# A change to a kernel

A Trainium2 kernel in Tile. Each change is traced through the code before it is run; then its result is given, and at the end why.

## The inputs

From the reference program:

~~~python
D_MODEL = 1024
BATCH = 1
SEQ = 512
DEPTH = 2
DEC_BATCH = 1
DEC_SEQ = 32
PAST_LEN = 128
CHUNK = 64
N_MIXERS = 2
N_CONV = (DEPTH + 1) // 2
N_ATTN = DEPTH // 2
N_HEADS = 8
HEAD_DIM = 64
V_DIM = 2 * HEAD_DIM
D_FF = 2816
CONV_WIDTH = 31
CONV_STATE = CONV_WIDTH - 1
Q_BLOCK = 128
EPS = 1e-6
FFN_RES = 0.5
kernel_name = "streaming_conformer_diffattn_hybrid"
_first_inputs = setup_inputs
~~~

The reference program's inputs, by name, type and shape:

~~~text
x_prompt: float32 [1, 512, 1024]
x_sample: float32 [1, 32, 1024]
cache_k: float32 [1, 1, 128, 16, 64]
cache_v: float32 [1, 1, 128, 8, 128]
state_conv: float32 [1, 1, 30, 1024]
ffn1_norm: float32 [2, 1024]
ffn1_w_gate: float32 [2, 1024, 2816]
ffn1_w_up: float32 [2, 1024, 2816]
ffn1_w_down: float32 [2, 2816, 1024]
mix_norm: float32 [2, 1024]
ffn2_norm: float32 [2, 1024]
ffn2_w_gate: float32 [2, 1024, 2816]
ffn2_w_up: float32 [2, 1024, 2816]
ffn2_w_down: float32 [2, 2816, 1024]
conv_w_pw1: float32 [1, 1024, 2048]
conv_b_pw1: float32 [1, 2048]
conv_w_dw: float32 [1, 31, 1024]
conv_b_dw: float32 [1, 1024]
conv_ln_g: float32 [1, 1024]
conv_ln_b: float32 [1, 1024]
conv_w_pw2: float32 [1, 1024, 1024]
conv_b_pw2: float32 [1, 1024]
attn_w_qkv: float32 [1, 1024, 3072]
attn_lambda_q1: float32 [1, 64]
attn_lambda_k1: float32 [1, 64]
attn_lambda_q2: float32 [1, 64]
attn_lambda_k2: float32 [1, 64]
attn_subln: float32 [1, 128]
attn_w_o: float32 [1, 1024, 1024]
final_norm: float32 [1024]
~~~

## The kernel

This version passes the check below.

~~~python
import math
from contextlib import ExitStack
import concourse.bass as bass
import concourse.tile as tile
from concourse import mybir
from concourse._compat import with_exitstack
from concourse.masks import make_identity
F32 = mybir.dt.float32
F32R = mybir.dt.float32r
AF = mybir.ActivationFunctionType
ALU = mybir.AluOpType
AX = mybir.AxisListType
P = 128
NPR = 512
NSM = 32
T = NPR + NSM
HT = T // 2
DM = 1024
KD = DM // P
DFF = 2816
KF = DFF // P
NH = 8
PAST = 128
CW = 31
ST = CW - 1
UE = ST + NPR + ST + NSM
EPS = 1e-6
LI = 0.8 - 0.6 * math.exp(-0.3)
BIG = -float(2.0 ** 100)
DCH = (8, 7, 7)
V_F1 = 0
V_MIX = 16
V_F2 = 32
V_FIN = 48
V_BPW1 = 56
V_BDW = 72
V_LNG = 80
V_LNB = 88
V_BPW2 = 96
V_SUB = 104
V_LAM = 105
V_DW = 109
V_BDX = V_DW + KD * CW
V_N = V_BDX + 4 * KD
SCHED = {
    False: dict(s=((3, 6, 10), (7, 10, 14), (12, 16, 20), (18, 22, 27)), vt=13, pv=31, sm=(5, 8, 12, 17),
                n=((22, 24), (34, 36)), f=(0, 0, 0), w=(4, 4, 4)),
    True: dict(s=((3, 5, 8), (6, 9, 12), (10, 13, 16), (14, 17, 20)), vt=10, pv=22, sm=(5, 7, 9, 13),
               n=((16, 18), (23, 24)), f=(0, 0, 0), w=(4, 4, 4)),
}
D_T = (0, 1, 2, 3)
P_T = (4, 5, 6, 7)
NU = (NPR + 2 * 32) // 4
NX = NU + 8
NJ = 9
@with_exitstack
def trunk_kernel(ctx, tc, xT, ckT, cv, stT, stP, wtp, vec, gu0, dn0, pw1, pw2, gu1, dn1,
                 gu2, dn2, qkv, wo, gu3, dn3, yT, kT, vT, cpT, csT):
    nc = tc.nc
    const = ctx.enter_context(tc.tile_pool(name="const", bufs=1))
    xp = ctx.enter_context(tc.tile_pool(name="xp", bufs=1))
    wraw = ctx.enter_context(tc.tile_pool(name="wraw", bufs=3))
    wsp = ctx.enter_context(tc.tile_pool(name="wsp", bufs=3))
    tp = ctx.enter_context(tc.tile_pool(name="tp", bufs=2))
    def f32(t):
        return t.bitcast(F32)
    def halves(t):
        return t.rearrange("p (a n) -> p a n", a=2)
    vecs = const.tile([P, V_N], F32, name="vecs")
    ident = const.tile([P, P], F32, name="ident")
    ones_d = const.tile([P, P], F32, name="ones_d")
    ones_e = const.tile([P, P], F32, name="ones_e")
    one_1 = const.tile([64, P], F32, name="one_1")
    eps_t = const.tile([P, 1], F32, name="eps_t")
    ones_m = const.tile([P, P], F32, name="ones_m")
    sel = const.tile([P, 64], F32, name="sel")
    neglam = const.tile([P, 1], F32, name="neglam")
    lamcol = const.tile([P, 1], F32, name="lamcol")
    subc = const.tile([P, 1], F32, name="subc")
    lprod = const.tile([64, 2], F32, name="lprod")
    lexp = const.tile([P, 2], F32, name="lexp")
    x = [xp.tile([P, T], F32, name=f"x{k}") for k in range(KD)]
    def vcol(c):
        return vecs[:, c:c + 1]
    chunks = []
    def add_rows(ap):
        for m in range(ap.shape[0]):
            chunks.append((ap[m], ap.shape[2]))
    def add_down(ap):
        for o in range(KD):
            c = 0
            for n in DCH:
                chunks.append((ap[o, :, c * P:(c + n) * P], n * P))
                c += n
    for g, d, mid in ((gu0, dn0, (pw1, pw2)), (gu1, dn1, ()), (gu2, dn2, (qkv, wo)), (gu3, dn3, ())):
        add_rows(g)
        add_down(d)
        for w in mid:
            add_rows(w)
    WMAX = 1024
    RAWB, LOOK = 3, 2
    raw_t, spl_t = {}, {}
    pos = {"load": 0, "split": 0, "get": 0}
    def w_load():
        i = pos["load"]
        if i >= len(chunks):
            return
        ap, n = chunks[i]
        t = wraw.tile([P, WMAX], F32, tag="wr", name="wr")
        nc.sync.dma_start(out=t[:, :n], in_=ap)
        raw_t[i] = t
        pos["load"] += 1
    def w_split():
        i = pos["split"]
        if i >= len(chunks):
            return
        n = chunks[i][1]
        r = raw_t.pop(i)
        hi = wsp.tile([P, WMAX], F32R, tag="whi", name="whi")
        lo = wsp.tile([P, WMAX], F32R, tag="wlo", name="wlo")
        nc.scalar.activation(out=hi[:, :n], in_=r[:, :n], func=AF.Copy)
        nc.vector.tensor_tensor(out=lo[:, :n], in0=r[:, :n], in1=f32(hi[:, :n]), op=ALU.subtract)
        spl_t[i] = (hi, lo)
        pos["split"] += 1
        w_load()
    def w_ahead(i):
        while pos["split"] <= min(i, len(chunks) - 1):
            w_split()
    def w_get(look=LOOK):
        i = pos["get"]
        pos["get"] += 1
        w_ahead(i + look)
        return spl_t.pop(i)
    def mm3(ps, w, c, xh, xl, first, last):
        hi, lo = w
        a = c * P
        wh, wl = hi[:, a:a + P], lo[:, a:a + P]
        for s in range(2):
            nc.tensor.matmul(out=ps[:, s, :HT], lhsT=wh, rhs=xh[:, s * HT:(s + 1) * HT],
                             start=first, stop=False)
        for s in range(2):
            nc.tensor.matmul(out=ps[:, s, :HT], lhsT=wh, rhs=xl[:, s * HT:(s + 1) * HT],
                             start=False, stop=False)
        for s in range(2):
            nc.tensor.matmul(out=ps[:, s, :HT], lhsT=wl, rhs=xh[:, s * HT:(s + 1) * HT],
                             start=False, stop=last)
    def pv(ps):
        return ps[:, :, :HT]
    xh, xl = {}, {}
    nst = {}
    def norm_tile(k, gc, split=True, sq=True):
        if split:
            h = xp.tile([P, T], F32R, tag=f"xh{k}", name=f"xh{k}")
            l = xp.tile([P, T], F32R, tag=f"xl{k}", name=f"xl{k}")
            nc.scalar.activation(out=h, in_=x[k], func=AF.Copy, scale=vcol(gc + k))
            nc.vector.scalar_tensor_tensor(out=l, in0=x[k], scalar=vcol(gc + k), in1=f32(h),
                                           op0=ALU.mult, op1=ALU.subtract)
            xh[k], xl[k] = h, l
        if sq:
            norm_sq(k)
    def norm_sq(k):
        if k == 0:
            nst["acc"] = tp.tile([P, T], F32, tag="acc", name="acc", bufs=1)
            nc.scalar.activation(out=nst["acc"], in_=x[k], func=AF.Square)
        else:
            sq = tp.tile([P, T], F32, tag="sq", name="sq", bufs=1)
            nc.scalar.activation(out=sq, in_=x[k], func=AF.Square)
            nc.vector.tensor_tensor(out=nst["acc"], in0=nst["acc"], in1=sq, op=ALU.add)
    def bcast_sum(ps, lhs, src, n=T):
        if n == T:
            for s in range(2):
                nc.tensor.matmul(out=ps[:, s, :HT], lhsT=lhs, rhs=src[:, s * HT:(s + 1) * HT],
                                 start=True, stop=True)
        else:
            nc.tensor.matmul(out=ps, lhsT=lhs, rhs=src, start=True, stop=True)
    def norm_fin(ps, table=AF.Silu):
        bcast_sum(ps, ones_d, nst["acc"])
        r = tp.tile([P, T], F32, tag="r", name="r", bufs=1)
        nc.scalar.activation(out=halves(r), in_=pv(ps), func=AF.Sqrt, bias=eps_t)
        if table is not None:
            nc.scalar.preload_act_table(table)
        nc.vector.reciprocal(out=r, in_=r)
        nst["r"] = r
    def split(src, h, l):
        nc.scalar.activation(out=h, in_=src, func=AF.Copy)
        nc.vector.tensor_tensor(out=l, in0=src, in1=f32(h), op=ALU.subtract)
    def proj(ps, w, last=None):
        for k in range(KD):
            mm3(ps, w, k, xh[k], xl[k], k == 0, k == KD - 1)
    def ffn(alloc, done, first=False):
        with tc.tile_pool(name="hp", bufs=1) as hp:
            hh, hl = [], []
            for m in range(KF):
                pg = alloc()
                w = w_get()
                if m == 0 and first:
                    for k in range(KD):
                        norm_sq(k)
                proj(pg, w)
                if m == 0 and not first:
                    norm_fin(alloc())
                pu = alloc()
                w = w_get()
                proj(pu, w)
                if m == 0 and first:
                    norm_fin(alloc())
                r = halves(nst["r"])
                g = tp.tile([P, T], F32, tag="g", name="g")
                u = tp.tile([P, T], F32, tag="u", name="u")
                nc.vector.tensor_tensor(out=halves(g), in0=pv(pg), in1=r, op=ALU.mult)
                nc.scalar.activation(out=g, in_=g, func=AF.Silu)
                nc.vector.tensor_tensor(out=halves(u), in0=pv(pu), in1=r, op=ALU.mult)
                nc.vector.tensor_tensor(out=g, in0=g, in1=u, op=ALU.mult)
                h = hp.tile([P, T], F32R, name=f"hh{m}")
                l = hp.tile([P, T], F32R, name=f"hl{m}")
                split(g, h, l)
                hh.append(h)
                hl.append(l)
            for o in range(KD):
                ps = alloc()
                k = 0
                for n in DCH:
                    w = w_get()
                    for c in range(n):
                        mm3(ps, w, c, hh[k], hl[k], k == 0, k == KF - 1)
                        k += 1
                nc.vector.scalar_tensor_tensor(out=halves(x[o]), in0=pv(ps), scalar=0.5, in1=halves(x[o]),
                                               op0=ALU.mult, op1=ALU.add)
                done(o)
    def conv(alloc, next_gc):
        with tc.tile_pool(name="cp", bufs=1) as cp, \
             tc.tile_pool(name="dp", bufs=1, space=bass.MemoryType.DRAM) as dp:
            conv_body(alloc, next_gc, cp, dp)
    def conv_body(alloc, next_gc, cp, dp):
        NO = UE - ST
        taps = []
        u_t, c_t, x_t = {}, {}, {}
        wt = {}
        wtn = [0]
        def ct(tag, shape, dt=F32, bufs=1):
            return cp.tile(shape, dt, tag=tag, name=tag, bufs=bufs)
        def wt_load():
            i = wtn[0]
            if i < 4 * len(P_T):
                t = ct("wt", [P, NJ * P], bufs=4)
                nc.sync.dma_start(out=t, in_=wtp[i])
                wt[i] = t
                wtn[0] += 1
        def pop(n):
            for _ in range(min(n, len(taps))):
                taps.pop(0)()
        def queue_taps(j):
            e = u_t[j]
            acc = []
            def tap(t):
                if t == 0:
                    acc.extend((ct(f"c{j}", [P, NO]), ct(f"d{j}", [P, NO])))
                    c_t[j] = acc[0]
                a = acc[t % 2]
                wcol = vcol(V_DW + j * CW + t)
                if t == 0:
                    nc.scalar.activation(out=a, in_=e[:, t:t + NO], func=AF.Identity, scale=wcol, bias=vcol(V_BDW + j))
                elif t == 1:
                    nc.scalar.activation(out=a, in_=e[:, t:t + NO], func=AF.Copy, scale=wcol)
                else:
                    nc.vector.scalar_tensor_tensor(out=a, in0=e[:, t:t + NO], scalar=wcol, in1=a,
                                                   op0=ALU.mult, op1=ALU.add)
            tap(0)
            tap(1)
            for t in range(2, CW):
                taps.append(lambda t=t: tap(t))
            taps.append(lambda: nc.vector.tensor_tensor(out=acc[0], in0=acc[0], in1=acc[1], op=ALU.add))
        def segs(j, dst):
            c = c_t[j]
            if j in D_T:
                return [(dst[:, 0:NPR], c[:, 0:NPR]), (dst[:, NPR:T], c[:, NPR + ST:NO])]
            out = []
            for d0, d1, n0, n1 in ((0, NPR, 0, 128), (NPR, T, 136, 144)):
                out.append((dst[:, d0:d1].rearrange("q (n p) -> q n p", p=4),
                            c[:, :, n0:n1].rearrange("q p n -> q n p")))
            return out
        def pw1_pair(j, first):
            pg = alloc()
            proj(pg, w_get())
            if first:
                norm_fin(alloc(), AF.Sigmoid)
            r = halves(nst["r"])
            a = tp.tile([P, T], F32, tag="u", name="a")
            g = tp.tile([P, T], F32, tag="g", name="g")
            nc.vector.tensor_tensor(out=halves(g), in0=pv(pg), in1=r, op=ALU.mult)
            nc.scalar.activation(out=g, in_=g, func=AF.Sigmoid, bias=vcol(V_BPW1 + KD + j))
            pop(5)
            pa = alloc()
            proj(pa, w_get())
            nc.vector.tensor_tensor(out=halves(a), in0=pv(pa), in1=r, op=ALU.mult)
            if j in D_T:
                e = ct(f"u{j}", [P, UE])
                nc.gpsimd.memset(e[:, 0:ST], 0.0)
                nc.gpsimd.dma_start(out=e[:, ST + NPR:2 * ST + NPR], in_=stT[:, j, :])
                for d0, s0, n in ((ST, 0, NPR), (2 * ST + NPR, NPR, NSM)):
                    nc.vector.scalar_tensor_tensor(out=e[:, d0:d0 + n], in0=a[:, s0:s0 + n],
                                                   scalar=vcol(V_BPW1 + j), in1=g[:, s0:s0 + n],
                                                   op0=ALU.add, op1=ALU.mult)
                nc.gpsimd.dma_start(out=cpT[:, j, :], in_=e[:, NPR:NPR + ST])
                nc.gpsimd.dma_start(out=csT[:, j, :], in_=e[:, UE - ST:UE])
                u_t[j] = e
                queue_taps(j)
            else:
                e = ct(f"u{j}", [P, 4, NU])
                nc.gpsimd.dma_start(out=e[:, :, 128:136], in_=stP[:, j])
                for d0, s0, n in ((0, 0, 128), (136, NPR, 8)):
                    nc.vector.scalar_tensor_tensor(out=e[:, :, d0:d0 + n].rearrange("q s n -> q n s"),
                                                   in0=a[:, s0:s0 + 4 * n].rearrange("q (n s) -> q n s", s=4),
                                                   scalar=vcol(V_BPW1 + j),
                                                   in1=g[:, s0:s0 + 4 * n].rearrange("q (n s) -> q n s", s=4),
                                                   op0=ALU.add, op1=ALU.mult)
                d = dp.tile([4, 4, 32, NU], F32, tag="du", name="du", bufs=2)
                for q in range(4):
                    nc.sync.dma_start(out=d[q].rearrange("s c n -> c s n"), in_=e[32 * q:32 * q + 32])
                xt = ct("X", [P, 4, NX], bufs=3)
                nc.gpsimd.memset(xt[:, :, 0:8], 0.0)
                nc.sync.dma_start(out=xt[:, :, 8:NX], in_=d.rearrange("g s c n -> (s c) g n"))
                x_t[j] = xt
                cs = ct("cs", [P, 64], bufs=2)
                for z, n0 in ((0, 120), (32, 136)):
                    nc.gpsimd.tensor_copy(out=cs[:, z:z + 32].rearrange("q (n s) -> q n s", s=4),
                                          in_=e[:, :, n0:n0 + 8].rearrange("q s n -> q n s"))
                nc.gpsimd.dma_start(out=cpT[:, j, :], in_=cs[:, 2:32])
                nc.gpsimd.dma_start(out=csT[:, j, :], in_=cs[:, 34:64])
            pop(5)
        def pconv(j):
            ps = alloc()
            xt = x_t.pop(j)
            cv_sb = ct("cvP", [P, 4, NU], bufs=2)
            b = 4 * P_T.index(j)
            for q in range(4):
                o = ps[:, q % 2, (q // 2) * 256:(q // 2) * 256 + NU]
                w = wt.pop(b + q)
                for t in range(NJ):
                    nc.tensor.matmul(out=o, lhsT=w[:, t * P:(t + 1) * P], rhs=xt[:, q, t:t + NU],
                                     start=t == 0, stop=t == NJ - 1)
                wt_load()
            for q in range(4):
                o = ps[:, q % 2, (q // 2) * 256:(q // 2) * 256 + NU]
                nc.scalar.activation(out=cv_sb[:, q, :], in_=o, func=AF.Identity, bias=vcol(V_BDX + 4 * j + q))
            d = dp.tile([4, 4, 32, NU], F32, tag="dc", name="dc", bufs=2)
            nc.sync.dma_start(out=d.rearrange("g p c n -> (p c) g n"), in_=cv_sb)
            c = ct(f"c{j}", [P, 4, NU])
            for q in range(4):
                nc.sync.dma_start(out=c[32 * q:32 * q + 32], in_=d[q].rearrange("p c n -> c p n"))
            c_t[j] = c
        dtl = {}
        mu = ct("mu", [P, T])
        sde = ct("sde", [P, T])
        sqe = ct("sqe", [P, T])
        def center(j, eng):
            t = ct(f"d{j}", [P, T])
            for (o, i_), (m, _) in zip(segs(j, t), segs(j, mu)):
                eng.tensor_tensor(out=o, in0=i_, in1=m, op=ALU.subtract)
            dtl[j] = t
        def square(j, accum):
            t = dtl[j]
            q = ct("sqc", [P, T], bufs=2)
            nc.scalar.activation(out=q, in_=t, func=AF.Square)
            if accum == 0:
                nc.gpsimd.tensor_copy(out=sde, in_=t)
                nc.gpsimd.tensor_copy(out=sqe, in_=q)
            elif accum == 1:
                nc.gpsimd.tensor_tensor(out=sde, in0=sde, in1=t, op=ALU.add)
                nc.gpsimd.tensor_tensor(out=sqe, in0=sqe, in1=q, op=ALU.add)
            return q
        def acc_mm(ps, src, first, last):
            for s in range(2):
                nc.tensor.matmul(out=ps[:, s, :HT], lhsT=ones_d, rhs=src[:, s * HT:(s + 1) * HT],
                                 start=first, stop=last)
        for _ in range(4):
            wt_load()
        csum = ct("csum", [P, T])
        for j in range(KD):
            pw1_pair(j, j == 0)
            if j == P_T[2]:
                pconv(P_T[0])
                pop(10)
        while len(taps) > 2 * (CW - 1):
            pop(1)
        for n, j in enumerate(D_T[:2]):
            for o, i_ in segs(j, csum):
                if n == 0:
                    nc.gpsimd.tensor_copy(out=o, in_=i_)
                else:
                    nc.gpsimd.tensor_tensor(out=o, in0=o, in1=i_, op=ALU.add)
        pconv(P_T[1])
        pop(12)
        pm = alloc()
        for s in range(2):
            nc.tensor.matmul(out=pm[:, s, :HT], lhsT=ones_m, rhs=csum[:, s * HT:(s + 1) * HT], start=True, stop=True)
        nc.scalar.activation(out=halves(mu), in_=pv(pm), func=AF.Copy)
        center(D_T[0], nc.gpsimd)
        center(D_T[1], nc.gpsimd)
        center(P_T[0], nc.gpsimd)
        while len(taps) > CW - 1:
            pop(1)
        pconv(P_T[2])
        square(D_T[0], 0)
        square(D_T[1], 1)
        center(D_T[2], nc.gpsimd)
        center(P_T[1], nc.gpsimd)
        pop(12)
        pconv(P_T[3])
        square(P_T[0], 1)
        square(D_T[2], 1)
        square(P_T[1], 1)
        pop(len(taps))
        late = (P_T[2], D_T[3], P_T[3])
        pd = alloc()
        pq = alloc()
        for n, j in enumerate(late):
            center(j, nc.vector)
            q = square(j, 2)
            if n == 1:
                acc_mm(pd, sde, False, False)
                acc_mm(pq, sqe, False, False)
            acc_mm(pd, dtl[j], n == 0, n == len(late) - 1)
            acc_mm(pq, q, n == 0, n == len(late) - 1)
        d2 = ct("csum", [P, T])
        rs = ct("mu", [P, T])
        nb = ct("sde", [P, T])
        nc.scalar.activation(out=halves(d2), in_=pv(pd), func=AF.Square)
        nc.scalar.preload_act_table(AF.Sqrt)
        nc.vector.tensor_tensor(out=halves(rs), in0=pv(pq), in1=halves(d2), op=ALU.subtract)
        nc.scalar.activation(out=rs, in_=rs, func=AF.Sqrt, bias=eps_t)
        nc.scalar.preload_act_table(AF.Silu)
        nc.vector.reciprocal(out=rs, in_=rs)
        nc.vector.scalar_tensor_tensor(out=halves(nb), in0=pv(pd), scalar=-1.0, in1=halves(rs),
                                       op0=ALU.mult, op1=ALU.mult)
        yh, yl = [], []
        def y_lo(j):
            l = ct(f"c{j}", [P, T], F32R)
            nc.vector.tensor_tensor(out=l, in0=dtl[j], in1=f32(yh[j]), op=ALU.subtract)
            yl.append(l)
        for j in range(KD):
            t = dtl[j]
            nc.vector.tensor_tensor(out=t, in0=t, in1=rs, op=ALU.mult)
            nc.vector.tensor_tensor(out=t, in0=t, in1=nb, op=ALU.add)
            if j:
                y_lo(j - 1)
            nc.scalar.activation(out=t, in_=t, func=AF.Silu, scale=vcol(V_LNG + j), bias=vcol(V_LNB + j))
            h = ct(f"u{j}", [P, T], F32R)
            nc.scalar.activation(out=h, in_=t, func=AF.Copy)
            yh.append(h)
        y_lo(KD - 1)
        pss = [alloc() for _ in range(4)]
        for k in range(KD):
            if k % 2 == 0:
                w = w_get()
            for q in range(4):
                mm3(pss[q], w, (k % 2) * 4 + q, yh[k], yl[k], k == 0, k == KD - 1)
        def fin(o, ps):
            nc.vector.scalar_tensor_tensor(out=halves(x[o]), in0=pv(ps), scalar=vcol(V_BPW2 + o),
                                           in1=halves(x[o]), op0=ALU.add, op1=ALU.add)
        for o in range(4):
            fin(o, pss[o])
        for o in range(4):
            norm_tile(o, next_gc)
        for o in range(4, KD):
            ps = alloc()
            w = w_get()
            for k in range(KD):
                mm3(ps, w, k, yh[k], yl[k], k == 0, k == KD - 1)
            fin(o, ps)
            norm_tile(o, next_gc)
    def attn(mm, at, done):
        with tc.tile_pool(name="ap", bufs=1) as ap:
            attn_body(mm, at, done, ap)
    def attn_body(mm, at, done, ap):
        sc = 0.125
        st = {}
        oh, ol = {}, {}
        def A(tag, shape, dt=F32, bufs=1):
            return ap.tile(shape, dt, tag=tag, name=tag, bufs=bufs)
        pl = at()
        nc.vector.tensor_tensor(out=lprod[:, 0:1], in0=vecs[0:64, V_LAM:V_LAM + 1],
                                in1=vecs[0:64, V_LAM + 1:V_LAM + 2], op=ALU.mult)
        nc.vector.tensor_tensor(out=lprod[:, 1:2], in0=vecs[0:64, V_LAM + 2:V_LAM + 3],
                                in1=vecs[0:64, V_LAM + 3:V_LAM + 4], op=ALU.mult)
        nc.tensor.matmul(out=pl[:, 0:2], lhsT=one_1, rhs=lprod, start=True, stop=True)
        nc.scalar.activation(out=lexp, in_=pl[:, 0:2], func=AF.Exp)
        nc.vector.scalar_tensor_tensor(out=neglam, in0=lexp[:, 1:2], scalar=-LI, in1=lexp[:, 0:1],
                                       op0=ALU.add, op1=ALU.subtract)
        nc.vector.memset(lamcol, 1.0)
        for p0 in (32, 96):
            nc.vector.tensor_copy(out=lamcol[p0:p0 + 32, :], in_=neglam[p0:p0 + 32, :])
        nc.vector.tensor_scalar(out=subc, in0=vcol(V_SUB), scalar1=1.0 - LI, scalar2=None, op0=ALU.mult)
        ck = A("ck", [P, NH * PAST])
        cvt = A("cv", [P, NH * P])
        nc.gpsimd.dma_start(out=ck, in_=ckT)
        nc.gpsimd.dma_start(out=cvt, in_=cv)
        def fin_q(h):
            ps = st.pop(("m", h, 0))
            qf = tp.tile([P, T], F32, tag="g", name="qf")
            nc.vector.tensor_tensor(out=halves(qf), in0=pv(ps), in1=halves(nst["r"]), op=ALU.mult)
            qh, ql = A("qh", [P, NPR], F32R, 2), A("ql", [P, NPR], F32R, 2)
            split(qf[:, :NPR], qh, ql)
            qz = A("qz", [P, 64], F32, 2)
            nc.gpsimd.memset(qz, 0.0)
            nc.gpsimd.tensor_copy(out=qz[0:64, 0:32], in_=qf[0:64, NPR:T])
            nc.gpsimd.tensor_copy(out=qz[64:128, 32:64], in_=qf[64:128, NPR:T])
            st[h] = {"qh": qh, "ql": ql, "qz": qz}
        def fin_k(h):
            ps = st.pop(("m", h, 1))
            kf = tp.tile([P, T], F32, tag="u", name="kf")
            nc.vector.tensor_tensor(out=halves(kf), in0=pv(ps), in1=halves(nst["r"]), op=ALU.mult)
            nc.gpsimd.dma_start(out=kT[:, h, :], in_=kf)
            kh, kl = A("kh", [P, NPR], F32R, 2), A("kl", [P, NPR], F32R, 2)
            split(kf[:, :NPR], kh, kl)
            ks = A("ks", [P, NSM], F32, 2)
            nc.gpsimd.tensor_copy(out=ks, in_=kf[:, NPR:T])
            st[h].update(ks=ks, kh=kh, kl=kl)
        def fin_v(h):
            ps = st.pop(("m", h, 2))
            vf = tp.tile([P, T], F32, tag="g", name="vf")
            nc.vector.tensor_tensor(out=halves(vf), in0=pv(ps), in1=halves(nst["r"]), op=ALU.mult)
            nc.gpsimd.dma_start(out=vT[:, h, :], in_=vf)
            st[h]["vf"] = vf
        def vtrans(h):
            d = st[h]
            p = at()
            for i in range(4):
                nc.tensor.transpose(p[:, i * P:(i + 1) * P], d["vf"][:, i * P:(i + 1) * P], ident)
            vh, vl = A("vh", [P, NPR], F32R, 2), A("vl", [P, NPR], F32R, 2)
            split(p, vh, vl)
            p2 = at()
            nc.tensor.transpose(p2[0:NSM, 0:P], d["vf"][:, NPR:T], ident)
            vs = A("vs", [P, P], F32, 2)
            nc.scalar.activation(out=vs[0:NSM, :], in_=p2[0:NSM, 0:P], func=AF.Copy)
            d.update(vh=vh, vl=vl, vs=vs)
        def small(tag):
            return tp.tile([P, 2], F32, tag=tag, name=tag, bufs=3)
        def sm_a(srcs, n, e):
            m = len(srcs)
            mx, nm, sm = small("mx"), small("nm"), small("sm")
            for c, p in enumerate(srcs):
                nc.vector.reduce_max(out=mx[:, c:c + 1], in_=p, axis=AX.X)
            nc.vector.tensor_scalar(out=nm[:, :m], in0=mx[:, :m], scalar1=-sc, scalar2=None, op0=ALU.mult)
            for c, p in enumerate(srcs):
                nc.scalar.activation(out=e[c][:, :n], in_=p, func=AF.Exp, scale=sc,
                                     bias=nm[:, c:c + 1], accum_out=sm[:, c:c + 1])
            return sm
        def s_a(h, i):
            d = st[h]
            n = P * (i + 1)
            p = [at(), at()]
            for c in range(2):
                pr = slice(c * 64, c * 64 + 64)
                qs = slice(i * P, i * P + P)
                for z, (a, b) in enumerate((("qh", "kh"), ("qh", "kl"), ("ql", "kh"))):
                    nc.tensor.matmul(out=p[c][:, :n], lhsT=d[a][pr, qs], rhs=d[b][pr, :n],
                                     start=z == 0, stop=z == 2)
                nc.vector.memset(p[c][0:64, n - 64:n], BIG)
            e = [A(f"e{c}", [P, 512], F32, 2) for c in range(2)]
            sm = sm_a([p[0][:, :n], p[1][:, :n]], n, e)
            d["s", i] = (e, sm)
        def s_b(h, i):
            d = st[h]
            n = P * (i + 1)
            e, sm = d.pop(("s", i))
            cf = small("cf")
            nc.vector.reciprocal(out=cf, in_=sm)
            nc.vector.tensor_tensor(out=cf[:, 1:2], in0=cf[:, 1:2], in1=neglam, op=ALU.mult)
            nc.scalar.activation(out=e[1][:, :n], in_=e[1][:, :n], func=AF.Copy, scale=cf[:, 1:2])
            nc.vector.scalar_tensor_tensor(out=e[0][:, :n], in0=e[0][:, :n], scalar=cf[:, 0:1], in1=e[1][:, :n],
                                           op0=ALU.mult, op1=ALU.add)
            d["a", i] = e[0]
        def atr(h, i):
            d = st[h]
            a = d.pop(("a", i))
            n = i + 1
            p = at()
            for kb in range(n):
                nc.tensor.transpose(p[:, kb * P:(kb + 1) * P], a[:, kb * P:(kb + 1) * P], ident)
            if i == 0:
                d["aT"] = [A(f"aT{z}", [P, 4 * 416], F32R) for z in range(2)]
            src = p[:, :n * P].rearrange("q (b n) -> q b n", n=P)
            th, tl = [t.rearrange("q (x n) -> q x n", n=P)[:, i:i + 3 * i + 1:3, :] if i else
                      t.rearrange("q (x n) -> q x n", n=P)[:, 0:1, :] for t in d["aT"]]
            nc.scalar.activation(out=th, in_=src, func=AF.Copy)
            nc.vector.tensor_tensor(out=tl, in0=src, in1=f32(th), op=ALU.subtract)
        def pvs(h):
            d = st[h]
            p = at()
            th, tl = d["aT"]
            for kb in range(4):
                q = slice(kb * P, NPR)
                ks = slice(kb * P, (kb + 1) * P)
                aq = slice(kb * 512, kb * 384 + NPR)
                for z, (a, b) in enumerate(((d["vh"], th), (d["vh"], tl), (d["vl"], th))):
                    nc.tensor.matmul(out=p[:, q], lhsT=a[:, ks], rhs=b[:, aq],
                                     start=(kb == 0 and z == 0), stop=(kb == 3 and z == 2))
            if "of" not in d:
                d["of"] = A("of", [P, T], F32, 3)
            nc.scalar.activation(out=d["of"][:, :NPR], in_=p, func=AF.Copy)
        def ss_a(j):
            p = at()
            for a in range(2):
                d = st[2 * j + a]
                rows = slice(64 * a, 64 * a + 64)
                nc.tensor.matmul(out=p[rows, 0:PAST], lhsT=d["qz"], rhs=ck[:, (2 * j + a) * PAST:(2 * j + a + 1) * PAST],
                                 start=True, stop=True)
                nc.tensor.matmul(out=p[rows, PAST:PAST + NSM], lhsT=d["qz"], rhs=d["ks"],
                                 start=True, stop=True)
            n = PAST + NSM
            e = A("es", [P, n])
            st["s"] = (e, sm_a([p[:, :n]], n, [e]))
        def ss_b(j):
            e, sm = st.pop("s")
            cf = small("cf")
            nc.vector.reciprocal(out=cf[:, 0:1], in_=sm[:, 0:1])
            nc.vector.tensor_tensor(out=cf[:, 0:1], in0=cf[:, 0:1], in1=lamcol, op=ALU.mult)
            nc.vector.tensor_scalar(out=e, in0=e, scalar1=cf[:, 0:1], scalar2=None, op0=ALU.mult)
            st["e"] = e
        def st_(j):
            e = st.pop("e")
            p = at()
            nc.tensor.matmul(out=p[:, 0:64], lhsT=e[:, 0:PAST], rhs=sel, start=True, stop=True)
            nc.tensor.matmul(out=p[0:NSM, 64:128], lhsT=e[:, PAST:PAST + NSM], rhs=sel, start=True, stop=True)
            aT = A("aTs", [P, 128])
            nc.vector.tensor_copy(out=aT[:, 0:64], in_=p[:, 0:64])
            nc.vector.tensor_copy(out=aT[0:NSM, 64:128], in_=p[0:NSM, 64:128])
            st["aTs"] = aT
        def sv_(j):
            aT = st.pop("aTs")
            p = at()
            for a in range(2):
                h = 2 * j + a
                o = p[:, a * NSM:(a + 1) * NSM]
                nc.tensor.matmul(out=o, lhsT=cvt[:, h * P:(h + 1) * P],
                                 rhs=aT[:, 32 * a:32 * a + 32], start=True, stop=False)
                nc.tensor.matmul(out=o, lhsT=st[h]["vs"][0:NSM, :],
                                 rhs=aT[0:NSM, 64 + 32 * a:96 + 32 * a], start=False, stop=True)
            for a in range(2):
                d = st[2 * j + a]
                if "of" not in d:
                    d["of"] = A("of", [P, T], F32, 3)
                nc.vector.tensor_copy(out=d["of"][:, NPR:T], in_=p[:, a * NSM:(a + 1) * NSM])
        def hn_a(h):
            d = st[h]
            of = d["of"]
            sq = tp.tile([P, T], F32, tag="acc", name="sqo", bufs=1)
            nc.scalar.activation(out=sq, in_=of, func=AF.Square)
            y = tp.tile([P, T], F32, tag="sq", name="rv", bufs=1)
            z = A("rz", [P, T])
            for c in range(2):
                p = at()
                nc.tensor.matmul(out=p[:, :HT], lhsT=ones_e, rhs=sq[:, c * HT:(c + 1) * HT], start=True, stop=True)
                nc.scalar.activation(out=z[:, c * HT:(c + 1) * HT], in_=p[:, :HT], func=AF.Identity, bias=eps_t)
            nc.scalar.activation(out=y, in_=z, func=AF.Ln)
            nc.scalar.activation(out=y, in_=y, func=AF.Exp, scale=-0.5)
            nc.vector.scalar_tensor_tensor(out=z, in0=z, scalar=-0.5, in1=y, op0=ALU.mult, op1=ALU.mult)
            d["n"] = (y, z)
        def hn_b(h):
            d = st.pop(h)
            of = d["of"]
            y, z = d["n"]
            nc.vector.tensor_tensor(out=z, in0=z, in1=y, op=ALU.mult)
            nc.vector.scalar_tensor_tensor(out=y, in0=z, scalar=1.5, in1=y, op0=ALU.add, op1=ALU.mult)
            nc.vector.scalar_tensor_tensor(out=of, in0=of, scalar=subc, in1=y, op0=ALU.mult, op1=ALU.mult)
            oh[h], ol[h] = A(f"oh{h}", [P, T], F32R), A(f"ol{h}", [P, T], F32R)
            split(of, oh[h], ol[h])
        ev = []
        def at_step(t, f, *a):
            ev.append((t, len(ev), f, a))
        w0 = pos["get"]
        for h in range(NH):
            b = 24 * h + 16
            c = SCHED[h == NH - 1]
            for i, ts in enumerate(c["s"]):
                for t, f in zip(ts, (s_a, s_b, atr)):
                    at_step(b + t, f, h, i)
            at_step(b + c["vt"], vtrans, h)
            at_step(b + c["pv"], pvs, h)
            if h % 2:
                for t, f in zip(c["sm"], (ss_a, ss_b, st_, sv_)):
                    at_step(b + t, f, h // 2)
                for g, ts in enumerate(c["n"]):
                    for t, f in zip(ts, (hn_a, hn_b)):
                        at_step(b + t, f, h - 1 + g)
            for i, f in enumerate((fin_q, fin_k, fin_v)):
                at_step(24 * h + 8 * i + 8 + c["f"][i], f, h)
                at_step(24 * h + 8 * i + c["w"][i], w_ahead, w0 + 3 * h + i + LOOK)
        ev.sort(key=lambda e: (e[0], e[1]))
        now = [0]
        def run_due(lim):
            while ev and ev[0][0] <= lim:
                _, _, f, a = ev.pop(0)
                f(*a)
        def step():
            now[0] += 1
            run_due(now[0])
        for h in range(NH):
            for t in range(3):
                ps = mm()
                st["m", h, t] = ps
                w = w_get(0)
                for k in range(KD):
                    mm3(ps, w, k, xh[k], xl[k], k == 0, k == KD - 1)
                    if k == KD - 1:
                        if h == 0 and t == 0:
                            norm_fin(mm(), None)
                            nc.scalar.preload_act_table_set("natural_log_exp_and_others")
                    step()
        ps2 = [mm(), mm()]
        w2 = [w_get(), w_get(1)]
        for kr in (range(NH - 2), range(NH - 2, NH - 1), range(NH - 1, NH)):
            if kr[0] == NH - 1:
                run_due(10 ** 6)
            for o in range(2):
                for k in kr:
                    while k not in oh:
                        step()
                    mm3(ps2[o], w2[o], k, oh[k], ol[k], k == 0, k == NH - 1)
                    step()
        for o in range(KD):
            if o < 2:
                ps = ps2[o]
            else:
                ps = mm()
                w = w_get()
                for k in range(NH):
                    mm3(ps, w, k, oh[k], ol[k], k == 0, k == NH - 1)
            nc.vector.tensor_tensor(out=halves(x[o]), in0=pv(ps), in1=halves(x[o]), op=ALU.add)
            done(o)
    def final(al):
        def done(o):
            sq = tp.tile([P, T], F32, tag="sq", name="sq", bufs=1)
            if o == 0:
                nst["acc"] = tp.tile([P, T], F32, tag="acc", name="acc", bufs=1)
                nc.scalar.activation(out=nst["acc"], in_=x[o], func=AF.Square)
            else:
                nc.scalar.activation(out=sq, in_=x[o], func=AF.Square)
                if o < KD - 1:
                    nc.vector.tensor_tensor(out=nst["acc"], in0=nst["acc"], in1=sq, op=ALU.add)
            nst["last"] = sq
            nc.scalar.activation(out=x[o], in_=x[o], func=AF.Copy, scale=vcol(V_FIN + o))
        ffn(al, done)
        with tc.tile_pool(name="yp", bufs=1) as yp:
            ps = al()
            for s, src in ((0, nst["acc"]), (1, nst["last"])):
                for z in range(2):
                    nc.tensor.matmul(out=ps[:, z, :HT], lhsT=ones_d, rhs=src[:, z * HT:(z + 1) * HT],
                                     start=s == 0, stop=s == 1)
            r = tp.tile([P, T], F32, tag="r", name="r", bufs=1)
            nc.scalar.activation(out=halves(r), in_=pv(ps), func=AF.Sqrt, bias=eps_t)
            nc.vector.reciprocal(out=r, in_=r)
            for k in range(KD):
                e = nc.gpsimd if k in (2, 5) else nc.vector
                t = yp.tile([P, T], F32, name=f"y{k}")
                e.tensor_tensor(out=t, in0=x[k], in1=r, op=ALU.mult)
                (nc.sync if k % 2 else nc.scalar).dma_start(out=yT[:, k, :], in_=t)
    with tc.manual_schedule():
        nc.scalar.preload_act_table(AF.Silu)
        nc.sync.dma_start(out=vecs, in_=vec)
        for k in range(KD):
            nc.sync.dma_start(out=x[k], in_=xT[:, k, :])
            if k == 0:
                w_load()
        for _ in range(RAWB - 1):
            w_load()
        make_identity(nc, ident)
        nc.vector.memset(ones_d, 1.0 / DM)
        nc.vector.memset(ones_e, 1.0 / P)
        nc.vector.memset(one_1, 1.0)
        nc.vector.memset(eps_t, EPS)
        nc.vector.memset(ones_m, 1.0 / (2 * P))
        nc.vector.memset(sel, 0.0)
        for a in range(2):
            for c in range(2):
                p0 = 64 * a + 32 * c
                nc.vector.tensor_copy(out=sel[p0:p0 + 32, 32 * a:32 * a + 32], in_=ident[p0:p0 + 32, p0:p0 + 32])
        for k in range(KD):
            norm_tile(k, V_F1, sq=False)
            if k == 0:
                w_split()
        def psum(n, shape, pool, tag, bufs):
            def f():
                return pool.tile(shape, F32, tag=tag, name=tag, bufs=bufs)
            return f
        with tc.tile_pool(name="psa", bufs=4, space=bass.MemoryType.PSUM) as pp:
            al = psum(4, [P, 2, 512], pp, "a", 4)
            ffn(al, lambda o: norm_tile(o, V_MIX), True)
            conv(al, V_F2)
            ffn(al, lambda o: norm_tile(o, V_F1 + KD))
            ffn(al, lambda o: norm_tile(o, V_MIX + KD))
        with tc.tile_pool(name="psb", bufs=2, space=bass.MemoryType.PSUM) as pp:
            attn(psum(2, [P, 2, 512], pp, "m", 2), psum(4, [P, 512], pp, "t", 4), lambda o: norm_tile(o, V_F2 + KD))
        with tc.tile_pool(name="psc", bufs=4, space=bass.MemoryType.PSUM) as pp:
            al = psum(4, [P, 2, 512], pp, "c", 4)
            final(al)
def _stripes(w, order=None):
    import numpy as np
    k, m = w.shape
    a = w.reshape(k // P, P, m // P, P).transpose(2, 1, 0, 3).reshape(m // P, P, (k // P) * P)
    return a if order is None else a[np.asarray(order)]
def kernel(**inputs):
    import numpy as np
    import concourse.bacc as bacc
    from concourse.bass_utils import run_bass_kernel_spmd
    I = {n: np.asarray(v) for n, v in inputs.items()}
    def cols(v):
        return np.asarray(v).reshape(-1, P).T
    def feat(a):
        return np.asarray(a).reshape(a.shape[0], KD, P).transpose(2, 1, 0)
    pad = [np.concatenate([I[n][0], np.zeros(64, I[n].dtype)])[:, None]
           for n in ("attn_lambda_q1", "attn_lambda_k1", "attn_lambda_q2", "attn_lambda_k2")]
    dw = I["conv_w_dw"][0].T.reshape(KD, P, CW).transpose(1, 0, 2).reshape(P, KD * CW)
    bd = I["conv_b_dw"][0].reshape(KD, 4, 1, 32)
    bdx = np.broadcast_to(bd, (KD, 4, 4, 32)).transpose(2, 3, 0, 1).reshape(P, KD * 4)
    stp = np.concatenate([np.zeros((2, DM), np.float32), I["state_conv"][0, 0]], axis=0)
    stp = stp.reshape(8, 4, KD, P).transpose(3, 2, 1, 0)
    wd = I["conv_w_dw"][0].reshape(CW, KD, 4, 32)
    wtp = np.zeros((len(P_T), 4, P, NJ * P), np.float32)
    ar = np.arange(32)
    for n, t in enumerate(P_T):
        for j in range(NJ):
            for a in range(4):
                for b in range(4):
                    k = 4 * j + a - b - 2
                    if 0 <= k < CW:
                        for q in range(4):
                            wtp[n, q, a * 32 + ar, j * P + b * 32 + ar] = wd[k, t, q]
    wtp = wtp.reshape(4 * len(P_T), P, NJ * P)
    vec = np.concatenate([cols(I["ffn1_norm"]), cols(I["mix_norm"]), cols(I["ffn2_norm"]),
                          cols(I["final_norm"]), cols(I["conv_b_pw1"]), cols(I["conv_b_dw"]),
                          cols(I["conv_ln_g"]), cols(I["conv_ln_b"]), cols(I["conv_b_pw2"]),
                          cols(I["attn_subln"])] + pad + [dw, bdx], axis=1)
    x = np.concatenate([I["x_prompt"][0], I["x_sample"][0]], axis=0)
    pair = [i for j in range(KD) for i in (j + KD, j)]
    trip = [i for j in range(NH) for i in (j, j + NH, j + 2 * NH)]
    def gate_up(n, i):
        g, u = _stripes(I[n + "_w_gate"][i]), _stripes(I[n + "_w_up"][i])
        return np.stack([g, u], axis=1).reshape(2 * KF, P, DM)
    w2 = I["conv_w_pw2"][0]
    pw2 = np.concatenate([w2[:, :512].reshape(4, 2, P, 512).transpose(0, 2, 1, 3).reshape(4, P, DM),
                          _stripes(w2[:, 512:])])
    arr = {
        "xT": feat(x),
        "ckT": I["cache_k"][0, 0].reshape(PAST, NH, P).transpose(2, 1, 0).reshape(P, NH * PAST),
        "cv": I["cache_v"][0, 0].reshape(PAST, NH * P),
        "stT": feat(I["state_conv"][0, 0]),
        "stP": stp, "wtp": wtp,
        "vec": vec,
        "gu0": gate_up("ffn1", 0), "dn0": _stripes(I["ffn1_w_down"][0]),
        "pw1": _stripes(I["conv_w_pw1"][0], pair), "pw2": pw2,
        "gu1": gate_up("ffn2", 0), "dn1": _stripes(I["ffn2_w_down"][0]),
        "gu2": gate_up("ffn1", 1), "dn2": _stripes(I["ffn1_w_down"][1]),
        "qkv": _stripes(I["attn_w_qkv"][0], trip), "wo": _stripes(I["attn_w_o"][0]),
        "gu3": gate_up("ffn2", 1), "dn3": _stripes(I["ffn2_w_down"][1]),
    }
    arr = {n: np.ascontiguousarray(v) for n, v in arr.items()}
    outs = {"yT": [P, KD, T], "kT": [P, NH, T], "vT": [P, NH, T], "cpT": [P, KD, ST], "csT": [P, KD, ST]}
    nc = bacc.Bacc("TRN2", target_bir_lowering=False, num_devices=1)
    aps = {n: nc.dram_tensor(n, v.shape, mybir.dt.from_np(v.dtype), kind="ExternalInput").ap() for n, v in arr.items()}
    aps.update({n: nc.dram_tensor(n, s, F32, kind="ExternalOutput").ap() for n, s in outs.items()})
    with tile.TileContext(nc) as tc:
        trunk_kernel(tc, **aps)
    res = run_bass_kernel_spmd(nc, [arr], core_ids=[0]).results[0]
    def tok(a):
        return np.ascontiguousarray(np.asarray(a).transpose(2, 1, 0).reshape(a.shape[2], -1))
    y, k, v = tok(res["yT"]), tok(res["kT"]), tok(res["vT"])
    return (y[None, :NPR], y[None, NPR:],
            k[:NPR].reshape(1, 1, NPR, 2 * NH, 64), v[:NPR].reshape(1, 1, NPR, NH, P),
            tok(res["cpT"])[None, None],
            k[NPR:].reshape(1, 1, NSM, 2 * NH, 64), v[NPR:].reshape(1, 1, NSM, NH, P),
            tok(res["csT"])[None, None])
~~~

## The check

Each version is built for the chip and then run in the instruction-level simulator with its race detector on. The run must end, and the outputs must be finite and agree with the reference within bounds. A version can fail by a data race, a semaphore race, a deadlock, NaN or inf, wrong values, a read of memory that it has not written, or a refusal by the build. The simulator fills memory that was never written with NaN and refuses most reads of bytes that still belong to an earlier tile. Tile gives a tile its slot at its first write; tiles of one tag take their slots in the order in which the code first writes them, while other ready work may be reordered; a deadlock over slots is found when the kernel is built.

## Change 1, to the kernel above

~~~diff
--- before.py
+++ after.py
@@ -73,6 +73,7 @@
     one_1 = const.tile([64, P], F32, name="one_1")
     eps_t = const.tile([P, 1], F32, name="eps_t")
     ones_m = const.tile([P, P], F32, name="ones_m")
+    selq = const.tile([P, 4, P], F32, name="selq")
     sel = const.tile([P, 64], F32, name="sel")
     neglam = const.tile([P, 1], F32, name="neglam")
     lamcol = const.tile([P, 1], F32, name="lamcol")
@@ -173,6 +174,29 @@
                                  start=True, stop=True)
         else:
             nc.tensor.matmul(out=ps, lhsT=lhs, rhs=src, start=True, stop=True)
+    QT = T // 4
+    def quarter_sum(ps, lhs, src, first=True, last=True):
+        for g in range(4):
+            nc.tensor.matmul(out=ps[32 * g:32 * g + 32, 0:QT], lhsT=lhs[:, 0:32], rhs=src[:, g * QT:(g + 1) * QT],
+                             start=first, stop=last)
+    def quarter_bcast(ps, src):
+        for g in range(4):
+            nc.tensor.matmul(out=ps[:, g // 2, (g % 2) * QT:(g % 2 + 1) * QT], lhsT=selq[:, g, :], rhs=src,
+                             start=True, stop=True)
+    def quarter_rsqrt(dst, src, table):
+        nc.scalar.activation(out=dst, in_=src, func=AF.Sqrt, bias=eps_t)
+        if table is not None:
+            nc.scalar.preload_act_table(table)
+        nc.vector.reciprocal(out=dst, in_=dst)
+    def norm_fast(alloc, srcs, table):
+        p = alloc()
+        for i, src in enumerate(srcs):
+            quarter_sum(p[:, 0, :], ones_d, src, i == 0, i == len(srcs) - 1)
+        r4 = tp.tile([P, QT], F32, tag="r4", name="r4", bufs=1)
+        quarter_rsqrt(r4, p[:, 0, 0:QT], table)
+        pb = alloc()
+        quarter_bcast(pb, r4)
+        return pb
     def norm_fin(ps, table=AF.Silu):
         bcast_sum(ps, ones_d, nst["acc"])
         r = tp.tile([P, T], F32, tag="r", name="r", bufs=1)
@@ -190,20 +214,24 @@
     def ffn(alloc, done, first=False):
         with tc.tile_pool(name="hp", bufs=1) as hp:
             hh, hl = [], []
-            for m in range(KF):
+            def gate_up(m):
                 pg = alloc()
                 w = w_get()
                 if m == 0 and first:
                     for k in range(KD):
                         norm_sq(k)
                 proj(pg, w)
-                if m == 0 and not first:
+                if m == 0 and not first or m == 1 and first:
                     norm_fin(alloc())
+                    if m == 1:
+                        evict(0, *held.pop())
                 pu = alloc()
-                w = w_get()
-                proj(pu, w)
+                proj(pu, w_get())
                 if m == 0 and first:
-                    norm_fin(alloc())
+                    held.append((pg, pu))
+                else:
+                    evict(m, pg, pu)
+            def evict(m, pg, pu):
                 r = halves(nst["r"])
                 g = tp.tile([P, T], F32, tag="g", name="g")
                 u = tp.tile([P, T], F32, tag="u", name="u")
@@ -216,6 +244,9 @@
                 split(g, h, l)
                 hh.append(h)
                 hl.append(l)
+            held = []
+            for m in range(KF):
+                gate_up(m)
             for o in range(KD):
                 ps = alloc()
                 k = 0
@@ -283,7 +314,9 @@
             pg = alloc()
             proj(pg, w_get())
             if first:
-                norm_fin(alloc(), AF.Sigmoid)
+                pb = norm_fast(alloc, [nst["acc"]], AF.Sigmoid)
+                nst["r"] = tp.tile([P, T], F32, tag="r", name="r", bufs=1)
+                nc.scalar.activation(out=halves(nst["r"]), in_=pv(pb), func=AF.Copy)
             r = halves(nst["r"])
             a = tp.tile([P, T], F32, tag="u", name="a")
             g = tp.tile([P, T], F32, tag="g", name="g")
@@ -353,6 +386,7 @@
         mu = ct("mu", [P, T])
         sde = ct("sde", [P, T])
         sqe = ct("sqe", [P, T])
+        sqn = [0]
         def center(j, eng):
             t = ct(f"d{j}", [P, T])
             for (o, i_), (m, _) in zip(segs(j, t), segs(j, mu)):
@@ -360,7 +394,8 @@
             dtl[j] = t
         def square(j, accum):
             t = dtl[j]
-            q = ct("sqc", [P, T], bufs=2)
+            sqn[0] += 1
+            q = tp.tile([P, T], F32, tag=("sq", "acc")[sqn[0] % 2], name="sqc", bufs=1)
             nc.scalar.activation(out=q, in_=t, func=AF.Square)
             if accum == 0:
                 nc.gpsimd.tensor_copy(out=sde, in_=t)
@@ -375,64 +410,69 @@
                                  start=first, stop=last)
         for _ in range(4):
             wt_load()
-        csum = ct("csum", [P, T])
+        def shift():
+            pm = alloc()
+            c = c_t[D_T[0]]
+            for o, src in ((pm[:, 0, 0:HT], c[:, 0:HT]), (pm[:, 1, 0:NPR - HT], c[:, HT:NPR]),
+                           (pm[:, 1, NPR - HT:HT], c[:, NPR + ST:NO])):
+                nc.tensor.matmul(out=o, lhsT=ones_m, rhs=src, start=True, stop=True)
+            nc.scalar.activation(out=halves(mu), in_=pv(pm), func=AF.Copy)
+        def taps_left(n):
+            while len(taps) > n * (CW - 1):
+                pop(1)
         for j in range(KD):
             pw1_pair(j, j == 0)
-            if j == P_T[2]:
+            if j == 4:
+                taps_left(3)
+                shift()
+                center(D_T[0], nc.gpsimd)
+            elif j == 5:
+                square(D_T[0], 0)
+            elif j == 6:
                 pconv(P_T[0])
                 pop(10)
-        while len(taps) > 2 * (CW - 1):
-            pop(1)
-        for n, j in enumerate(D_T[:2]):
-            for o, i_ in segs(j, csum):
-                if n == 0:
-                    nc.gpsimd.tensor_copy(out=o, in_=i_)
-                else:
-                    nc.gpsimd.tensor_tensor(out=o, in0=o, in1=i_, op=ALU.add)
+                taps_left(2)
+                center(D_T[1], nc.gpsimd)
+        square(D_T[1], 1)
         pconv(P_T[1])
+        center(P_T[0], nc.gpsimd)
         pop(12)
-        pm = alloc()
-        for s in range(2):
-            nc.tensor.matmul(out=pm[:, s, :HT], lhsT=ones_m, rhs=csum[:, s * HT:(s + 1) * HT], start=True, stop=True)
-        nc.scalar.activation(out=halves(mu), in_=pv(pm), func=AF.Copy)
-        center(D_T[0], nc.gpsimd)
-        center(D_T[1], nc.gpsimd)
-        center(P_T[0], nc.gpsimd)
-        while len(taps) > CW - 1:
-            pop(1)
         pconv(P_T[2])
-        square(D_T[0], 0)
-        square(D_T[1], 1)
+        square(P_T[0], 1)
+        pop(10)
+        taps_left(1)
         center(D_T[2], nc.gpsimd)
         center(P_T[1], nc.gpsimd)
-        pop(12)
+        pop(4)
         pconv(P_T[3])
-        square(P_T[0], 1)
         square(D_T[2], 1)
         square(P_T[1], 1)
+        pop(12)
+        center(P_T[2], nc.gpsimd)
+        square(P_T[2], 1)
         pop(len(taps))
-        late = (P_T[2], D_T[3], P_T[3])
-        pd = alloc()
-        pq = alloc()
-        for n, j in enumerate(late):
-            center(j, nc.vector)
-            q = square(j, 2)
-            if n == 1:
-                acc_mm(pd, sde, False, False)
-                acc_mm(pq, sqe, False, False)
-            acc_mm(pd, dtl[j], n == 0, n == len(late) - 1)
-            acc_mm(pq, q, n == 0, n == len(late) - 1)
-        d2 = ct("csum", [P, T])
-        rs = ct("mu", [P, T])
-        nb = ct("sde", [P, T])
-        nc.scalar.activation(out=halves(d2), in_=pv(pd), func=AF.Square)
+        pst = alloc()
+        center(D_T[3], nc.vector)
+        q = square(D_T[3], 2)
+        for i, src in enumerate((dtl[D_T[3]], q)):
+            quarter_sum(pst[:, i, :], ones_d, src, True, False)
+        for i, src in enumerate((sde, sqe)):
+            quarter_sum(pst[:, i, :], ones_d, src, False, False)
         nc.scalar.preload_act_table(AF.Sqrt)
-        nc.vector.tensor_tensor(out=halves(rs), in0=pv(pq), in1=halves(d2), op=ALU.subtract)
-        nc.scalar.activation(out=rs, in_=rs, func=AF.Sqrt, bias=eps_t)
-        nc.scalar.preload_act_table(AF.Silu)
-        nc.vector.reciprocal(out=rs, in_=rs)
-        nc.vector.scalar_tensor_tensor(out=halves(nb), in0=pv(pd), scalar=-1.0, in1=halves(rs),
-                                       op0=ALU.mult, op1=ALU.mult)
+        center(P_T[3], nc.vector)
+        q = square(P_T[3], 2)
+        for i, src in enumerate((dtl[P_T[3]], q)):
+            quarter_sum(pst[:, i, :], ones_d, src, False, True)
+        d2, rs4, nb4 = ct("d2", [P, QT]), ct("rs4", [P, QT]), ct("nb4", [P, QT])
+        nc.scalar.activation(out=d2, in_=pst[:, 0, 0:QT], func=AF.Square)
+        nc.vector.tensor_tensor(out=rs4, in0=pst[:, 1, 0:QT], in1=d2, op=ALU.subtract)
+        quarter_rsqrt(rs4, rs4, AF.Silu)
+        nc.vector.scalar_tensor_tensor(out=nb4, in0=pst[:, 0, 0:QT], scalar=-1.0, in1=rs4, op0=ALU.mult, op1=ALU.mult)
+        rs, nb = ct("mu", [P, T]), ct("sde", [P, T])
+        for dst, src in ((rs, rs4), (nb, nb4)):
+            p = alloc()
+            quarter_bcast(p, src)
+            nc.scalar.activation(out=halves(dst), in_=pv(p), func=AF.Copy)
         yh, yl = [], []
         def y_lo(j):
             l = ct(f"c{j}", [P, T], F32R)
@@ -743,18 +783,10 @@
             nc.scalar.activation(out=x[o], in_=x[o], func=AF.Copy, scale=vcol(V_FIN + o))
         ffn(al, done)
         with tc.tile_pool(name="yp", bufs=1) as yp:
-            ps = al()
-            for s, src in ((0, nst["acc"]), (1, nst["last"])):
-                for z in range(2):
-                    nc.tensor.matmul(out=ps[:, z, :HT], lhsT=ones_d, rhs=src[:, z * HT:(z + 1) * HT],
-                                     start=s == 0, stop=s == 1)
-            r = tp.tile([P, T], F32, tag="r", name="r", bufs=1)
-            nc.scalar.activation(out=halves(r), in_=pv(ps), func=AF.Sqrt, bias=eps_t)
-            nc.vector.reciprocal(out=r, in_=r)
+            pb = norm_fast(al, [nst["acc"], nst["last"]], None)
             for k in range(KD):
-                e = nc.gpsimd if k in (2, 5) else nc.vector
                 t = yp.tile([P, T], F32, name=f"y{k}")
-                e.tensor_tensor(out=t, in0=x[k], in1=r, op=ALU.mult)
+                nc.vector.tensor_tensor(out=halves(t), in0=pv(pb), in1=halves(x[k]), op=ALU.mult)
                 (nc.sync if k % 2 else nc.scalar).dma_start(out=yT[:, k, :], in_=t)
     with tc.manual_schedule():
         nc.scalar.preload_act_table(AF.Silu)
@@ -770,7 +802,10 @@
         nc.vector.memset(ones_e, 1.0 / P)
         nc.vector.memset(one_1, 1.0)
         nc.vector.memset(eps_t, EPS)
-        nc.vector.memset(ones_m, 1.0 / (2 * P))
+        nc.vector.memset(ones_m, 1.0 / P)
+        nc.gpsimd.memset(selq, 0.0)
+        for g in range(4):
+            nc.gpsimd.memset(selq[32 * g:32 * g + 1, g, :], 1.0)
         nc.vector.memset(sel, 0.0)
         for a in range(2):
             for c in range(2):
~~~

### Trace

1. Hunks in order.
- `selq` [128,4,128] fp32 is added to `const`.
- New helpers: `quarter_sum`, `quarter_bcast`, `quarter_rsqrt`, `norm_fast`. QT = 136; tag `r4`; PSUM tags `a` and `c`.
- `ffn` is split into `gate_up` and `evict`. With `first`, `norm_fin` moves to m = 1 and the pair of m = 0 is held.
- `pw1_pair(0)` uses `norm_fast` and a ScalarE copy into tag `r`.
- `square` takes `q` from `tp` tags `acc` and `sq` alternately.
- `csum` goes, `shift()` builds `mu` from tile 0 alone, taps and centring are reordered, statistics go into `pst`, and `d2`, `rs4`, `nb4` are new.
- `final` multiplies `x[k]` by PSUM `pb` on VectorE.
- `ones_m` becomes 1/128, and `selq` is filled by GpSimd.

2. PSUM slots in the first `ffn`: does tag `a` (4 slots) run out? At m = 0, pg0 and pu0 are written and held. At m = 1, pg1 is the third tile and the `norm_fin` tile the fourth. `evict(0, *held.pop())` is written before `pu = alloc()` and frees pg0 and pu0. It needs only `r`, which comes from the fourth tile, so pu1 gets a slot. `hh` is appended in the order 0, 1, 2. With `first` false, `m == 0 and not first` keeps the old order. No cycle arises.

3. Slots in `conv`. At j = 0, pg, p and pb are live, three of four, and `pa` is the fourth. `shift()` at j = 4 follows the reads of both pw1 tiles. `pst` stays live until `nb4` is written, and the two broadcast tiles come after it. In `final`, p and pb follow a finished down loop. Four slots suffice throughout.

4. `quarter_sum` flags. Group g writes partitions 32g..32g+31, columns 0:136, with `lhs[:, 0:32]` (K = 128, M = 32). The Trainium skill, "PSUM — Partial Sum Buffer", states that a first matmul clears the bits of its bank only on the quadrants it writes, and that groups in different quadrants of one bank are independent. In `final`, trip i = 0 starts quadrants 0, 1, 2, 3, and trip i = 1 adds onto each. The start at g = 3 leaves quadrant 0 set. For `pst`, `pst[:, 0, :]` and `pst[:, 1, :]` are separate 2 KiB banks, each started once per quadrant, then added to twice. The output starts 0, 32, 64, 96 are the tile positions that the Trainium skill, "TensorE: Matmul & The Clock Gate", lists, and it lets the output's start partition pick the column tile. All four use the same rows, so no two row tiles share a bank.

5. `quarter_bcast`. `selq[:, g, :]` is 1 on row 32g and 0 elsewhere, so out[m, n] = r4[32g, n], the tokens g·136 + n. The destination for g = 0..3 is bank 0 columns 0:136 and 136:272, then bank 1 likewise. `pv` reads `[:, :, :272]`, and 272 = 2·136, so token 408 (g = 3) is bank 1 column 136, which `halves` maps to 272 + 136. The second `start=True` in a bank clears bits, not data, and nothing accumulates. Could a zero weight meet NaN? `r4`, `rs4` and `nb4` are written on all 128 partitions from `p[:, 0, 0:QT]`, `pst[:, 1, 0:QT]` and `pst[:, 0, 0:QT]`, which the four groups cover fully.

6. `selq` fill. The zero memset covers the tile, then single-partition memsets start at 0, 32, 64, 96. Both are in SBUF, legal for GpSimd. The overlap is write after write on one tile, outside any critical section, which Tile tracks. The first read is in `conv`, long after.

7. Tap queue. Each D tile queues 29 taps plus the combine, 30 = CW − 1 entries, and each `pw1_pair` pops 10. At j = 0 the first `pop(5)` finds nothing, so 25 remain. Then j = 1 leaves 45, j = 2 leaves 65, j = 3 leaves 85, j = 4 leaves 75. `taps_left(3)` tests 75 > 90 and pops nothing. Popped so far: 120 − 75 = 45 ≥ 30, so `c0` is complete before `shift()`. After j = 5 there are 65, after j = 6 55, and `pop(10)` leaves 45: 75 popped ≥ 60, so `center(1)` is safe. After j = 7 35 remain, then `pop(12)` gives 23 and `pop(10)` gives 13: 107 ≥ 90 for `center(2)`. `pop(len(taps))` precedes `center(3)`.

8. Tag `d{j}`. `center` writes a new `d{j}` tile while the odd accumulator had that one slot. Its last reader is the combine, emitted earlier in each case by step 7.

9. `shift()`. With NO = 604 − 30 = 574, the sources are 0:272, 272:512 and 542:574. The destinations are 272 columns of bank 0, 240 of bank 1, then 240:272, widths matching. `ones_m` = 1/128 gives the mean of tile 0. Does a different shift change the result? With t = c − mu, the code forms E[t²] − E[t]², and `nb` = −E[t]·rs, so any per-token shift cancels. A mean over 128 of 1024 channels is close enough to avoid cancellation.

10. Coverage of the statistics. `sde` and `sqe` start with tile 0 (accum 0, at j = 5) and add 1, 4, 5... in the order 1, 4, 2, 5, 6. Tiles 3 and 7 enter by matmul. All eight count once. Each `center(P)` follows its `pconv`: 4 at j = 6, 5 before `center(P_T[0])`, 6, and 7 before the last pops. `pconv(P_T[3])` follows j = 7. Tag `X` (3 slots): X4 is consumed at j = 6 before X7 is written.

11. Tags `acc` and `sq`. Square 1 uses `acc`; the earlier `nst["acc"]` was last read by `norm_fast` at j = 0. Squares 2 to 6 alternate and are read by GpSimd adds emitted directly after. Square 7 (tile 3, `acc`) and square 8 (tile 7, `sq`) are read by `quarter_sum`. `norm_tile(0, next_gc)` later takes a fresh `acc`. No stale handle is read.

12. Reuse of `mu` and `sde`. `rs` is written after `center(P_T[3])`, the last reader of `mu`. `nb` follows the matmul that read `sde`.

13. Operands. `rs4` takes one PSUM input (`pst[:, 1]`) and `d2`; `nb4` likewise; `final` takes `pv(pb)` and `x[k]` on VectorE, with GpSimd removed from that path. ScalarE and VectorE both read bank 0 of `pst`, and `nb4` depends on `d2` through `rs4`. In-place Sqrt and reciprocal match their shapes. `eps_t` is [128,1].

14. SBUF. Added per partition: `selq` 2048 B, `r4` 544 B; in `cp` 3·544 = 1632 B against 3·2176 = 6528 B removed. The `ffn` phase: `hp` 44·2176 = 95744, `xp` 24·2176 = 52224, `wraw` 12288, `wsp` 24576, `tp` 7·2176 + 544 = 15776 plus 4 small tags × 3 × 32 = 384, `const` 1556 + 2560 + 256 + 2048 + about 200 = 6620. The total is about 207,600 B against about 212,992 B usable by the Trainium skill, "SBUF — State Buffer". Some 5,300 B remain, enough for padding. The `conv` phase shrinks. `ap` holds about 96 KB, near `hp`: 8192 + 16384 + 16384 + 13312 + 8192 + 6528 + 2176 + 34816 exceeds that, 105,984, plus 2,944 of small tiles = 108,928. With 111,870 outside it the sum is 220,800, above 212,992 even before the change, so the limit for this builder is nearer the 229,376 B active size, leaving about 8,500 B.

15. Weighing. No certain fault was found. The riskiest new access is the interleaved accumulation in `pst` across quadrants, closed by `out=ps[32 * g:32 * g + 32, 0:QT]` with one start per quadrant and bank. The remaining doubt is SBUF room in the attention phase, whose limit is inferred. The version is expected to pass.

Verdict before the run: it passes the check (chance of passing: 72 in 100).

### Result

The version deadlocked.

~~~text
DeadlockException: Deadlock detected!
Tile wr_5695 (needed by I-5696, InstDMACopy from kernel.py::111) is waiting for a slot of tag 'wr' (without tag= or offset=, a tile's tag is its name) of pool 'wraw' (bufs=3); all of that tag's slots are held by wr_5057, wr_5205, wr_5269.
Tile d2_5608 (needed by I-5611, InstActivation from kernel.py::467) is waiting for a slot of tag 'd2' (without tag= or offset=, a tile's tag is its name) of pool 'cp' (bufs=1); all of that tag's slots are held by d2_5489.
If the tiles on a line above must be live at the same time, raise bufs= for their tag or give some of them another tag.
  line 898, in kernel: with tile.TileContext(nc) as tc:
~~~

## Trying a fix

In `cp` (bufs=1), `d2_5608` waits for its first write by I-5611, an InstActivation, while `d2_5489` holds the slot. The tag clash comes from `ct("d2", [P, QT])`: `center(D_T[2], ...)` builds its tile with `ct(f"d{j}", [P, T])`, which is also tag `d2`. That tile stays in `dtl[2]` until the `for j in range(KD)` loop and `y_lo(2)`, both written after the statistics. Those statistics produce `rs` and `nb`, which the loop needs, so the slot cannot be freed. The `wr_5695` line is likely a consequence: splits that release the three `wr` slots queue behind the stuck ScalarE activation. The repair here gives the squared mean its own tag. A second buffer of `d2` would cost 2304 bytes instead of 544. `rs4` and `nb4` match no other tag.

~~~diff
--- before.py
+++ after.py
@@ -464,5 +464,5 @@
         for i, src in enumerate((dtl[P_T[3]], q)):
             quarter_sum(pst[:, i, :], ones_d, src, False, True)
-        d2, rs4, nb4 = ct("d2", [P, QT]), ct("rs4", [P, QT]), ct("nb4", [P, QT])
+        d2, rs4, nb4 = ct("dsq4", [P, QT]), ct("rs4", [P, QT]), ct("nb4", [P, QT])
         nc.scalar.activation(out=d2, in_=pst[:, 0, 0:QT], func=AF.Square)
         nc.vector.tensor_tensor(out=rs4, in0=pst[:, 1, 0:QT], in1=d2, op=ALU.subtract)
~~~

Tag `dsq4` has no earlier owner, so I-5611 can write and `dtl[2]` stays live. `cp` grows by 544 bytes to about 94 KB, still below `hp` at 95,744. Attention remains the tightest phase: its tiles recount to about 100,736 bytes beside 111,872 outside, 212,608 against about 212,800, and the patch does not alter it. That narrow margin, and anything after the old stop, such as the quarter broadcasts and `final`, are the remaining risks. Chance of passing: 87 in 100.

The patched version passed the check.

The run confirms that a tag of its own for the squared mean ends the deadlock and that no later fault was hidden; the patched version was not run on a chip. The patch cures the fault, adds no ordering and keeps the whole change, at the price of one small tile in `cp`. That the `wr` line was only a consequence fits the pass.

## Why change 1 failed

The deciding rule comes from the code and the message: tiles of one tag share its `bufs` slots, and a tag is the string after formatting, so two tiles live together need two slots or two tags. Before the change the same variable was safe through `d2 = ct("csum", [P, T])`: the earlier `csum` tile had its last read in the matmul into `pm`, long before.

On a chip. The build stops while the instructions are being ordered, so no program exists and nothing reaches a chip.

The trace in hindsight. Step 1 noted "`d2`, `rs4`, `nb4` are new", but the string `d2` was already a tag of `cp`, through `f"d{j}"` with j = 2. Step 8, "Tag `d{j}`", checked only `center` against the odd accumulator and never compared the expanded names with the literal tags. Step 12 checked reuse of `mu` and `sde` only. Step 15's "No certain fault was found" followed from that gap.

Step 14 also erred. It counted `d2` as new space, which became true only in the patched version, and overcounted `ap` by 8,192 B: the q, k, v splits take 24,576 and `e0`, `e1` 8,192, so `ap` is 97,792 + 2,944 = 100,736. With about 111,870 outside, the total is about 212,600, just under the usable space of about 212,800, so the inferred larger limit and "about 8,500 B" have no basis. This doubt was no fault: the patched version has the same attention tiles and builds.

To carry over. When a change adds a tile or gives one another tag, expand every formatted tag of the same pool, such as `f"d{j}"`, over its range and compare. On a match, count the tiles live at once against `bufs`. If they are more, check whether the last reader of a holding tile waits for the new tile, by data or by its place in an engine's queue.
